# A change to a kernel

A Trainium2 kernel in raw Bass. Each change is traced through the code before it is run; then its result is given, and at the end why.

## The inputs

From the reference program:

~~~python
D_MODEL = 1024
BATCH = 1
SEQ = 2048
DEPTH = 2
CHUNK = 64
D_MIX = D_MODEL
HEAD_DIM = 64
ATT_WIDTH = D_MIX // 2
ATT_HEADS = ATT_WIDTH // HEAD_DIM
ATT_KV_HEADS = ATT_HEADS // 4
ATT_GROUP = ATT_HEADS // ATT_KV_HEADS
KV_WIDTH = ATT_KV_HEADS * HEAD_DIM
WINDOW = 128
WINDOW_CHUNKS = WINDOW // CHUNK
POOL_WIDTH = D_MIX // 4
POOL_WINDOWS = (2, 4, 8, 16)
POOL_GROUPS = len(POOL_WINDOWS)
POOL_GROUP_DIM = POOL_WIDTH // POOL_GROUPS
RET_WIDTH = D_MIX // 4
RET_HEADS = RET_WIDTH // HEAD_DIM
ROPE_BASE = 10000.0
IN_SIZES = (ATT_WIDTH, KV_WIDTH, KV_WIDTH, POOL_WIDTH, RET_WIDTH, RET_WIDTH, RET_WIDTH, RET_WIDTH)
D_IN = sum(IN_SIZES)
IN_SPLITS = [int(s) for s in np.cumsum(IN_SIZES)[:-1]]
N_EXPERTS = 32
N_EXPERT_GROUPS = 8
EXPERTS_PER_GROUP = N_EXPERTS // N_EXPERT_GROUPS
TOP_K = 2
D_EXPERT = D_MODEL // 2
EPS = 1e-6
kernel_name = "hybrid_swa_pool_retention_grouped_moe"
_drawn_inputs = setup_inputs
def setup_inputs(seed: int = 0) -> dict:
    key = jax.random.key(seed)
    ks = jax.random.split(key, 16)
    f32 = jnp.float32
    n = lambda k, shape, sc: jax.random.normal(k, shape, f32) * sc
    return {
        "x": n(ks[0], (BATCH, SEQ, D_MODEL), 1.0),
        "norm_mix": 1.0 + n(ks[1], (DEPTH, D_MODEL), 0.1),
        "w_in": n(ks[2], (DEPTH, D_MODEL, D_IN), D_MODEL ** -0.5),
        "q_norm": 1.0 + n(ks[3], (DEPTH, HEAD_DIM), 0.1),
        "k_norm": 1.0 + n(ks[4], (DEPTH, HEAD_DIM), 0.1),
        "sinks": n(ks[5], (DEPTH, ATT_HEADS), 0.5),
        "pool_w": n(ks[6], (DEPTH, POOL_GROUPS, POOL_GROUP_DIM, POOL_GROUP_DIM), POOL_GROUP_DIM ** -0.5),
        "pool_scale": 1.0 + n(ks[7], (DEPTH, POOL_WIDTH), 0.1),
        "w_out": n(ks[8], (DEPTH, D_MIX, D_MODEL), 0.5 * D_MIX ** -0.5),
        "norm_ffn": 1.0 + n(ks[9], (DEPTH, D_MODEL), 0.1),
        "router_w": n(ks[10], (D_MODEL, N_EXPERTS), D_MODEL ** -0.5),
        "router_b": n(ks[11], (N_EXPERTS,), 0.01),
        "w_gate": n(ks[12], (DEPTH, N_EXPERTS, D_MODEL, D_EXPERT), D_MODEL ** -0.5),
        "w_up": n(ks[13], (DEPTH, N_EXPERTS, D_MODEL, D_EXPERT), D_MODEL ** -0.5),
        "w_down": n(ks[14], (DEPTH, N_EXPERTS, D_EXPERT, D_MODEL), 0.5 * D_EXPERT ** -0.5),
    }
def setup_inputs(seed=0):
    import zlib
    import numpy as np
    out = dict(_drawn_inputs(seed))
    spreads = {}
    factors = {'sinks': 6.636}
    for name, (base, spread) in spreads.items():
        noise = np.random.default_rng([zlib.crc32(name.encode()), seed]).standard_normal(out[name].shape)
        drawn = base * np.exp(spread * noise) if base else spread * noise
        out[name] = __import__('jax').numpy.asarray(drawn.astype(out[name].dtype))
    for name, factor in factors.items():
        out[name] = (out[name] * factor).astype(out[name].dtype)
    return out
~~~

## The kernel

This version passes the check below. Parts that the changes do not touch are left out, as marked.

~~~python
from contextlib import ExitStack
import numpy as np
import concourse.bass as bass
from concourse import mybir
P = 128
SEQ, D, DEPTH = 2048, 1024, 2
TILES = SEQ // P
DC = D // P
DIN = 2048
HD = 64
QW, KVW, UW, RW = 512, 128, 256, 256
Q0, K0, V0 = 0, QW, QW + KVW
# ... lines 13 to 15 left out
NE, DE = 32, 512
FC = DE // P
NT = 168
NT1 = NT - P
WIDTHS = (112, 128, 144, NT)
ROUNDS = -(-SEQ // NT)
STRIDE = ROUNDS * NT
PADS = 256
EPS = 1e-6
BIG = 1e30
ARENA = 25024
WINDOWS = (2, 4, 8, 16)
# ... lines 28 to 33 stand in the diff
CONSTS = {}
_at = 0
for _name, _n in (("ident", P), ("before", P), ("ones", P), ("causal", P), ("pool_cur", 4 * P),
                  ("pool_first", 4 * P), ("pool_prev", 4 * P), ("gamma", 128), ("rev8", 8),
                  ("rev32", 32), ("slot0", 32), ("thr", ROUNDS), ("token", 1)):
# ... lines 39 to 41 left out
def constant_arrays():
    c = np.zeros((P, NCONST), np.float64)
    def put(name, a):
        at, n = CONSTS[name]
        c[:, at:at + n] = np.asarray(a, np.float64).reshape(P, n)
# ... lines 47 to 51 left out
    cur, first, prev = (np.zeros((P, 4, P)) for _ in range(3))
    for n, w in enumerate(WINDOWS):
        band = (j - i >= 0) & (j - i < w)
        cur[:, n] = band / w - (i == j)
# ... lines 56 to 72 left out
    at = (np.arange(SEQ) % P + 1)[:, None]
    scale = np.concatenate([gamma[None] ** at, gamma[None] ** -at * HD ** -0.5], 1)
# ... lines 75 to 79 left out
def small_parameters(norm_mix, norm_ffn, q_norm, k_norm, sinks, pool_w, pool_scale, router_w, router_b):
# ... lines 81 to 85 left out
    router = np.broadcast_to(router_w.reshape(DC, P, NE).transpose(1, 0, 2).reshape(1, P, DC * NE), (DEPTH, P, DC * NE))
    bias = np.broadcast_to(router_b.reshape(1, 1, NE), (DEPTH, P, NE))
# ... lines 88 to 90 left out
def program(nc, x, small, w_in, w_out, w_gate, w_up, w_down, consts_d, rot_d, pads_d, out):
    hrows = nc.dram_tensor("hrows", (SEQ + PADS, D), F32).ap()
    table = nc.dram_tensor("table", (NE * STRIDE, 2), I32).ap()
    with ExitStack() as ctx:
        def sb(name, cols, dt=F32):
            return ctx.enter_context(nc.sbuf_tensor(name, [P, cols], dt))
        def sem(name):
            return ctx.enter_context(nc.semaphore(name))
        bank = [ctx.enter_context(nc.psum_tensor(f"bank{i}", [P, 512], F32)) for i in range(8)]
        bA, bB, bC, bD, bE, bF, bIP0, bIP1 = bank
        bIP = [bIP0, bIP1]
        cst = sb("cst", NCONST)
        def const(name, p0=0, p1=P):
            at, n = CONSTS[name]
            return cst[p0:p1, at:at + n]
        ident, before, ones, causal = (const(n) for n in ("ident", "before", "ones", "causal"))
# ... lines 107 to 116 stand in the diff
        pw = par[:, 26:154].rearrange("p (j e) -> p j e", j=2)
        pscale = par[:, 154:156]
        rw = par[:, 156:412].rearrange("p (d e) -> p d e", d=DC)
        rb = par[:, 412:444]
        qgs = sb("qgs", 1)
        base = sb("base", 32)
        count = sb("count", 4)
        rounds = sb("rounds", 1, I32)
        tab0 = sb("tab0", 64, I32)
        tab1 = sb("tab1", 64, I32)
        counts = sb("counts", 32, I32)
        cur = [sb(f"cur{b}", 4, I32) for b in range(2)]
        rows_in = [sb(f"rows_in{b}", 2, I32) for b in range(2)]
# ... lines 130 to 186 stand in the diff
        proj_psum, proj_ready = sem("proj_psum"), sem("proj_ready")
        qk_ready, rope_ready, pe_qkrT = sem("qk_ready"), sem("rope_ready"), sem("pe_qkrT")
        qkT_ready, rT_ready, pe_scores = sem("qkT_ready"), sem("rT_ready"), sem("pe_scores")
        neg_max, exp_done, probs_ready = sem("neg_max"), sem("exp_done"), sem("probs_ready")
        inner_ready, pe_h2T, h2T_ready, pe_router = sem("inner_ready"), sem("pe_h2T"), sem("h2T_ready"), sem("pe_router")
        pe_ykv, kvd_read, ysq_ready, z_ready = sem("pe_ykv"), sem("kvd_read"), sem("ysq_ready"), sem("z_ready")
        exp_gate, silu_ready, yc_ready = sem("exp_gate"), sem("silu_ready"), sem("yc_ready")
        pe_pT, pT_ready, pe_lin, pool_ready = sem("pe_pT"), sem("pT_ready"), sem("pe_lin"), sem("pool_ready")
        pe_ycT, ycT_ready, pe_pv, attn_ready = sem("pe_ycT"), sem("ycT_ready"), sem("pe_pv"), sem("attn_ready")
        vw_ready = sem("vw_ready")
        pe_oproj, x_new = sem("pe_oproj"), sem("x_new")
        sumsq_2, h2n_ready = sem("sumsq_2"), sem("h2n_ready")
        exp_router, picks_ready, pe_rank = sem("exp_router"), sem("picks_ready"), sem("pe_rank")
        rank_read = sem("rank_read")
        slots_ready = sem("slots_ready")
        passed = sem("passed")
# ... lines 203 to 208 stand in the diff
        x_adds = sem("x_adds")
        targets_ready = sem("targets_ready")
        block = ctx.enter_context(nc.Block())
        def gu_at(f, k, w):
            n = 2 * f + k
            return (bC, bD, bE)[n // 3][:, (n % 3) * NT:(n % 3) * NT + w]
        def wait_alone(e, s, value):
            e.wait_ge(s, value)
            e.sem_inc(passed, 1)
# ... lines 218 to 227 left out
        def has_next(s):
            return not isinstance(s, int) or s < TILES - 1
# ... lines 230 to 235 left out
        def half_count(l, s, b):
            if isinstance(s, int):
# ... lines 238 to 242 left out
        def rows(t):
            return bass.ds(t * P, P)
        @block.sync
        def _(e):
# ... lines 247 to 249 left out
            with e.Fori(0, DEPTH) as l:
                h0 = e.snap(halves)
                def load_x(dst, full, t):
                    with e.If(l == 0):
                        e.dma_start(dst, x[rows(t), :]).then_inc(full, 16)
                    with e.Else():
                        e.dma_start(dst, out[rows(t), :]).then_inc(full, 16)
                def load_par():
                    e.dma_start(par[:, :], small[bass.ds(l, 1)].rearrange("o p n -> p (o n)")).then_inc(par_full, 16)
# ... lines 259 to 265 stand in the diff
                wait_alone(e, down_done, h0 * 2 + 2)
                with e.If(l == 0):
                    wait_alone(e, x_adds, 1)
                    for k in range(PADS // P):
                        e.dma_start(hrows[SEQ + k * P:SEQ + (k + 1) * P, :], h2n).then_inc(pad_rows, 16)
                        e.dma_start(out[SEQ + k * P:SEQ + (k + 1) * P, :], h2n).then_inc(pad_rows, 16)
                with e.Else():
                    load_par()
                    wait_alone(e, x_adds, h0 * 2 + 1)
                    e.dma_start(xf[0], out[rows(0), :]).then_inc(xf_full[0], 16)
                e.dma_start(win[:, 3], w_in[bass.ds(l, 1), :, 1536:2048].rearrange(
                    "o (d p) c -> p (o d) c", p=P)).then_inc(win_full[3], 16)
                def rest():
                    e.dma_start(wout[:, :, :], w_out[bass.ds(l, 1)].rearrange(
                        "o (d p) c -> p (o d) c", p=P)).then_inc(wout_full, 16)
                    e.dma_start(table.rearrange("(p n) k -> p (n k)", p=P),
                                pads_d.rearrange("(p n) k -> p (n k)", p=P)).then_inc(table_clear, 16)
                def step(s, b, front, back, tail):
                    t0 = l * TILES + s
                    if tail:
                        wait_alone(e, h2n_ready, t0 - 1)
# ... lines 287 to 293 stand in the diff
                        e.dma_start(rt[b].rearrange("p n h d -> p (n h d)"), rot_d[rows(s), :]).then_inc(rt_full[b], 16)
                        if back:
                            wait_alone(e, hn_ready, t0)
                        if has_next(s):
                            load_x(xf[1 - b], xf_full[1 - b], s + 1)
                        if tail:
                            wait_alone(e, x_stored, (t0 - 1) * 16)
                        load_x(xr[b], xr_full[b], s)
                    if front and not back:
                        rest()
# ... lines 304 to 321 stand in the diff
                with e.Fori(0, R) as r:
                    h = e.snap(halves)
                    wait_alone(e, x_adds, h * 2 + 1)
                    def expert(i, half, b):
                        n = h * 2 + i
                        slot = i * STRIDE + r * NT
                        wait_alone(e, gu_done, n * 2 + 2)
                        e.dma_start(tab0[:, :].rearrange("p (e k) -> p e k", k=2)[:, bass.ds(i, 1)].rearrange("p o k -> p (o k)"),
                                    table[bass.ds(slot, P), :]).then_inc(tab_full[b], 16)
                        e.dma_start(tab1[0:NT1, :].rearrange("p (e k) -> p e k", k=2)[:, bass.ds(i, 1)].rearrange("p o k -> p (o k)"),
# ... lines 332 to 341 stand in the diff
            e.wait_ge(x_stored, DEPTH * TILES * 16)
            e.wait_ge(h_stored, DEPTH * TILES * 16)
            e.wait_ge(table_clear, DEPTH * 16)
            e.wait_ge(pad_rows, PADS // P * 32)
        @block.gpsimd
        def _(e):
            e.memset(h2n, 0.0)
            for k in range(2):
                e.memset(v0w[k], 0.0)
                e.memset(upv[k], 0.0)
            e.memset(kTr, 0.0)
            e.drain().then_inc(x_adds, 1)
            halves = e.alloc_register("pool_halves")
            e.reg_mov(halves, 0)
            with e.Fori(0, DEPTH) as l:
                wait_alone(e, table_clear, (l + 1) * 16)
                def step(s, b, front, back, tail):
                    t0 = l * TILES + s
                    o = 1 - b
                    if back:
                        wait_alone(e, silu_ready, t0)
                        wait_alone(e, z_ready, t0)
                        e.tensor_tensor(yc.rearrange("p (j a e) -> p a j e", j=2, a=2), z,
                                        sg.rearrange("p (j a e) -> p a j e", j=2, a=2), ALU.mult).then_inc(yc_ready, 1)
                    if tail:
                        wait_alone(e, slots_ready, t0 - 1)
                        for k in range(2):
                            e.indirect_dma_start(
                                table, bass.IndirectOffsetOnAxis(ap=sloti[b][:, k:k + 1].bitcast(U32), axis=0),
                                pay[b][:, 2 * k:2 * k + 2], None).then_inc(slots_written, 16)
                    if front:
                        wait_alone(e, proj_ready, t0 * 4 + 3)
                        wait_alone(e, rt_full[b], half_count(l, s, b))
                        src = proj[b][:, RQ0:RQ0 + 512].rearrange("p (h k d) -> p h k d", h=8, k=2)
                        dst = rk.rearrange("p (h k d) -> p h k d", h=8, k=2)
# ... lines 377 to 387 left out
                        e.tensor_copy(upv[b][96:128, :], proj[b][96:128, U0:U0 + UW]).then_inc(rope_ready, 1)
# ... lines 389 to 393 left out
                        e.tensor_copy(v0w[o][64:128, :], proj[b][64:128, V0:V0 + KVW]).then_inc(vw_ready, 1)
                        e.drain()
                    if tail:
                        wait_alone(e, slots_written, (t0 - 1) * 32)
                        e.nop().then_inc(slots_free, 1)
# ... lines 399 to 403 left out
                with e.Fori(0, R):
# ... lines 405 to 407 left out
                    def gather(i, half, b):
                        wait_alone(e, tab_full[b], (h + half + 1) * 32)
# ... lines 410 to 414 left out
                        e.indirect_dma_start(xg[0:NT1, 1, :], None, hrows, bass.IndirectOffsetOnAxis(
                            ap=rows_in[b][0:NT1, 1:2].bitcast(U32), axis=0)).then_inc(gathered, 16)
# ... lines 417 to 419 left out
                    def add(n, b, following=None):
                        wait_alone(e, y_read, n * 4 + 1)
# ... lines 422 to 430 left out
                        e.drain().then_inc(x_adds, 1)
# ... lines 432 to 448 left out
        def _(e):
# ... lines 450 to 454 left out
            with e.Fori(0, DEPTH) as l:
                e.wait_ge(par_full, (l + 1) * 16)
                def sumsq_front(s, b):
                    e.wait_ge(xf_full[b], half_count(l, s, b))
                    a(squares, xf[b], ACT.Square, accum_out=stat[:, 0:1]).then_inc(sumsq_f, 1)
                sumsq_front(0, 0)
                def step(s, b, front, back, tail):
                    t0 = l * TILES + s
                    o = 1 - b
                    if back:
# ... lines 465 to 468 left out
                        a(kTr[:, :, o, :], bD[:, 0:256].rearrange("p (g n) -> p g n", g=2), ACT.Copy,
                          scale=kg).then_inc(qkT_ready, 1)
                        e.wait_ge(proj_ready, t0 * 4)
                        a(eg, proj[o][:, RG0:RG0 + RW], ACT.Exp, scale=-1.0).then_inc(exp_gate, 1)
                    if front:
# ... lines 474 to 477 left out
                        a(proj[b][:, 0:512], bIP0[:, :], ACT.Copy).then_inc(proj_ready, 1)
                    if back:
                        e.wait_ge(neg_max, t0)
                        for k in range(2):
                            for g in range(4):
                                n = 4 * k + g
                                a(pr[:, k, g], (bC, bD)[k][:, g * P:(g + 1) * P], ACT.Exp, bias=stat[:, 16 + n:17 + n],
                                  scale=1.0, accum_out=stat[:, 24 + n:25 + n])
                        a(stat[:, 40:48], stat[:, 32:40], ACT.Exp).then_inc(exp_done, 1)
                    if front:
                        e.wait_ge(proj_psum, t0 * 4 + 2)
                        a(proj[b][:, 512:1024], bIP1[:, :], ACT.Copy).then_inc(proj_ready, 1)
                    if tail:
                        e.wait_ge(pe_router, t0 - 1)
                        a(es, bA[:, 0:32], ACT.Exp, scale=-1.0).then_inc(exp_router, 1)
# ... lines 493 to 497 left out
                    if front:
                        e.wait_ge(proj_psum, t0 * 4 + 3)
                        a(proj[b][:, 1024:1536], bIP0[:, :], ACT.Copy).then_inc(proj_ready, 1)
                    if back:
                        e.wait_ge(pe_pT, t0)
                        for k in range(2):
                            a(prT[:, k].rearrange("p g n -> p (g n)"), (bC, bD)[k][:, :], ACT.Copy)
                        e.drain().then_inc(pT_ready, 1)
                        e.wait_ge(pe_lin, t0)
                        for j in range(2):
                            a(mixT[:, 4 + j], bB[:, j * P:(j + 1) * P], ACT.Copy, scale=pscale[:, j:j + 1])
                        e.drain().then_inc(pool_ready, 1)
                    if front:
                        e.wait_ge(proj_psum, t0 * 4 + 4)
                        a(proj[b][:, 1536:2048], bIP1[:, :], ACT.Copy).then_inc(proj_ready, 1)
                    if back:
                        e.wait_ge(pe_pv, t0)
                        a(mixT[:, 0:4].rearrange("p j n -> p (j n)"), bF[:, :], ACT.Copy).then_inc(attn_ready, 1)
                        e.wait_ge(x_new, t0 * 2)
                        a(squares, xr[o], ACT.Square, accum_out=stat[:, 4:5]).then_inc(sumsq_2, 1)
                steps(e, step)
# ... lines 519 to 549 stand in the diff
        def _(e):
            v = nc.vector
            e.nop().then_inc(rank_read, 1)
            e.nop().then_inc(slots_free, 2)
# ... lines 554 to 559 stand in the diff
                w = dst.shape[1]
                val, y, t = newton[:, 0:w], newton[:, 16:16 + w], newton[:, 32:32 + w]
                v.tensor_scalar(val, src, 1.0 / n, EPS, ALU.mult, ALU.add)
                e.drain()
                v.tensor_scalar(t.bitcast(I32), val.bitcast(I32), 1, None, ALU.logical_shift_right)
                e.drain()
                v.tensor_scalar(y.bitcast(I32), t.bitcast(I32), -1.0, float(0x5f3759df), ALU.mult, ALU.add)
                e.drain()
                for k in range(3):
                    v.tensor_tensor(t, y, y, ALU.mult)
                    e.drain()
                    v.scalar_tensor_tensor(out=t, in0=t, scalar=-0.5, in1=val, op0=ALU.mult, op1=ALU.mult)
                    e.drain()
                    v.scalar_tensor_tensor(out=dst if k == 2 else y, in0=t, scalar=1.5, in1=y, op0=ALU.add, op1=ALU.mult)
                    e.drain()
            def bc(ap, shape):
                return ap.to_broadcast(shape)
            def norm_front(l, s):
                e.wait_ge(sumsq_f, l * TILES + s + 1)
                rstd(stat[:, 1:2], stat[:, 0:1], D)
            e.wait_ge(consts_full, 16)
            with e.Fori(0, DEPTH) as l:
# ... lines 582 to 586 left out
                def hn_of(s, b):
                    norm_front(l, s)
                    v.tensor_scalar(hn, xf[b], stat[:, 1:2], None, ALU.mult).then_inc(hn_ready, 1)
# ... lines 590 to 595 left out
                e.wait_ge(x_adds, e.snap(halves) * 2 + 1)
                hn_of(0, 0)
                def step(s, b, front, back, tail):
# ... lines 599 to 602 left out
                    if back:
                        e.wait_ge(pe_qkrT, t0)
                        v.tensor_copy(rT.rearrange("p j n -> p (j n)"), bE[:, :]).then_inc(rT_ready, 1)
# ... lines 606 to 631 left out
                    if back:
# ... lines 633 to 637 left out
                        v.tensor_tensor(sg, eg, proj[o][:, RG0:RG0 + RW], ALU.mult).then_inc(silu_ready, 1)
# ... lines 639 to 643 left out
                        v.tensor_tensor(pr.rearrange("p a g n -> p (a g) n"), pr.rearrange("p a g n -> p (a g) n"),
                                        bc(stat[:, 24:32].unsqueeze(2), [P, 8, P]), ALU.mult).then_inc(probs_ready, 1)
# ... lines 646 to 660 left out
                    if back:
                        e.wait_ge(pe_ycT, t0)
                        v.tensor_copy(mixT[:, 6:8].rearrange("p j n -> p (j n)"), bE[:, 0:256]).then_inc(ycT_ready, 1)
# ... lines 664 to 683 left out
                    if back:
                        for k in range(2):
# ... lines 686 to 689 left out
                            v.tensor_tensor(xr[o][:, cols], xr[o][:, cols], bIP[k][:, :], ALU.add).then_inc(x_new, 1)
# ... lines 691 to 698 left out
                        v.tensor_scalar(h2n, xr[o], stat[:, 5:6], None, ALU.mult).then_inc(h2n_ready, 1)
# ... lines 700 to 708 left out
                def route(l, s, b):
# ... lines 710 to 738 left out
                    v.tensor_tensor(pick, oh1, oh2, ALU.add).then_inc(picks_ready, 1)
# ... lines 740 to 747 left out
                def place(l, s, b):
# ... lines 749 to 759 left out
                    v.tensor_tensor_reduce(junk, oh1, slots, 1.0, 0.0, ALU.mult, ALU.add, slotf[:, 0:1])
                    e.drain()
                    v.tensor_tensor_reduce(junk, oh2, slots, 1.0, 0.0, ALU.mult, ALU.add, slotf[:, 1:2])
                    e.drain().then_inc(rank_read, 1)
                    v.tensor_copy(sloti[b][:, :], slotf).then_inc(slots_ready, 1)
                v.tensor_copy(tok[:, :], bc(const("token"), [P, 2]))
                e.drain()
                steps(e, step)
                v.tensor_tensor(base[:, :], base[:, :], const("slot0"), ALU.subtract)
# ... lines 769 to 772 left out
                v.tensor_scalar(junk[:, 0:ROUNDS], const("thr"), count[:, 0:1], None, ALU.is_lt)
                e.drain()
                v.tensor_reduce(count[:, 1:2], junk[:, 0:ROUNDS], X, ALU.add)
                e.drain()
                v.tensor_copy(rounds[:, :], count[:, 1:2]).then_inc(rounds_ready, 1)
                R = read_rounds(e, l)
                with e.Fori(0, R):
                    h = e.snap(halves)
# ... lines 781 to 800 stand in the diff
        def _(e):
            halves = e.alloc_register("pe_halves")
            e.reg_mov(halves, 0)
            mm = nc.tensor.matmul
            def tr(dst, src, m=P):
                return nc.tensor.transpose(dst, src, ident[0:m, 0:m])
            e.wait_ge(consts_full, 16)
            with e.Fori(0, DEPTH) as l:
                e.wait_ge(y_read, e.snap(halves) * 8 + 1)
                e.wait_ge(par_full, (l + 1) * 16)
                def step(s, b, front, back, tail):
                    t0 = l * TILES + s
                    o = 1 - b
                    first = isinstance(s, int) and s == 1
                    def chunk(n, part=(0, DC)):
# ... lines 816 to 853 left out
                    if back:
                        e.wait_ge(qkT_ready, t0)
                        for g in range(2):
                            for c in range(2):
                                for a in range(2):
                                    ph = slice(64 * a, 64 * a + 64)
                                    q = qT[ph, g, c].rearrange("p j n -> p (j n)")
                                    at = (2 * g + c) * P
                                    dst = (bC, bD)[a]
# ... lines 863 to 886 left out
                    if back:
# ... lines 888 to 893 left out
                        for g in range(4):
                            ph = slice(64 * (g % 2), 64 * (g % 2) + 64)
                            dst = bB[ph, 256 + P * (g // 2):256 + P * (g // 2) + P]
# ... lines 897 to 905 left out
                        for a in range(2):
                            for j in range(2):
                                ph = slice(64 * a, 64 * a + 64)
                                dst = (bE, bF)[a][:, 64 * j:64 * j + 64]
# ... lines 910 to 930 left out
                    if back:
                        e.wait_ge(pT_ready, t0)
                        e.wait_ge(vw_ready, t0)
                        for a in range(2):
                            ph = slice(64 * a, 64 * a + 64)
                            for g in range(2):
                                for c in range(2):
                                    val = (v0w[o] if c == 0 else proj[o][:, V0:V0 + KVW])[:, 64 * g:64 * g + 64]
                                    dst = bF[ph, :].rearrange("p (j n) -> p j n", j=4)[:, 2 * g:2 * g + 2, 64 * c:64 * c + 64]
                                    i = mm(dst, val, prT[:, a, 2 * g + c], start=True, stop=True)
                        i.then_inc(pe_pv, 1)
                    if tail:
                        e.wait_ge(picks_ready, t0 - 1)
                        mm(bA[:, 32:64], before, pick, start=True, stop=True)
                        mm(bA[:, 64:96], ones, pick, start=True, stop=True).then_inc(pe_rank, 1)
# ... lines 946 to 970 left out
                with e.Fori(0, R) as r:
                    h = e.snap(halves)
                    seen = e.snap(r * NT)
                    def x_in(n, first, ks=range(4)):
                        if ks[0] == 0:
                            e.wait_ge(gathered, (n + 1) * 32)
                        for k in ks:
                            if k < 2 and not first:
                                e.wait_ge(y_read, (n - 1) * 4 + k)
                            if k >= 2:
                                e.wait_ge(xT_read, n * 4 + k - 1)
                            for j in range(2):
                                d = 2 * k + j
                                at = (bA, bB)[k % 2][:, j * NT:j * NT + NT]
                                tr(at[:, 0:P], xg[:, 0, d * P:(d + 1) * P])
                                i = tr(at[:, P:NT], xg[0:NT1, 1, d * P:(d + 1) * P], NT1)
                            i.then_inc(pe_xT, 1)
                    def y_out(n, ks=range(4)):
                        if ks[0] == 0:
                            e.wait_ge(yT_ready, n)
                        for k in ks:
                            if k >= 2:
                                wait_alone(e, y_read, (n - 1) * 4 + k)
                            m0, m = (0, P) if k < 2 else (P, NT1)
                            for j in range(4):
# ... lines 996 to 1032 stand in the diff
                    def expert(i, half, b):
# ... lines 1034 to 1049 stand in the diff
                    experts(e, expert)
                    y_out(h * 2 + NE)
                    e.reg_add(halves, halves, NE // 2)
_SMALL = ["norm_mix", "norm_ffn", "q_norm", "k_norm", "sinks", "pool_w", "pool_scale", "router_w", "router_b"]
def kernel(**inputs):
# ... lines 1055 to 1058 left out
    arrays = {"x": inputs["x"].reshape(SEQ, D), "small": small_parameters(*(inputs[n] for n in _SMALL))}
    arrays.update((name, inputs[name]) for name in ("w_in", "w_out", "w_gate", "w_up", "w_down"))
# ... lines 1061 to 1064 left out
    out = nc.dram_tensor("out", (SEQ + PADS, D), F32, kind="ExternalOutput").ap()
    program(nc, *args, out)
    r = run_bass_kernel_spmd(nc, [arrays], core_ids=[0]).results[0]["out"]
    return r[:SEQ].reshape(1, SEQ, D)
~~~

## The check

Each version is built for the chip and then run in the instruction-level simulator with its race detector on. The run must end, and the outputs must be finite and agree with the reference within bounds. A version can fail by a data race, a semaphore race, a deadlock, NaN or inf, wrong values, a read of memory that it has not written, or a refusal by the build. The simulator fills memory that was never written with NaN and refuses most reads of bytes that still belong to an earlier tile. The race detector takes semaphore waits and drains, with what follows from them, as order. Queue order serves between TensorE's matmuls and transposes, except in the row-tile case below; on another engine it does not order a compute instruction's write after an earlier compute instruction's read, whatever the distance. It also counts as data races, when nothing orders them, two engines on one PSUM bank and 32-partition quadrant, reads included; two matmuls from different row tiles of one tiling mode into one bank and quadrant; and two Pool instructions in which different Q7 cores both read or both write the same 16 partitions, the cores being counted from each operand's start partition. A wait on an engine's compute instruction covers its earlier compute instructions. Most reads of SBUF or PSUM bytes last written under another tensor's name are refused, padding included.

## Change 1, to the kernel above

~~~diff
--- before.py
+++ after.py
@@ -28,6 +28,7 @@
 F32 = mybir.dt.float32
 I32 = mybir.dt.int32
 U32 = mybir.dt.uint32
+F32R = mybir.dt.float32r
 ALU = mybir.AluOpType
 ACT = mybir.ActivationFunctionType
 X = mybir.AxisListType.X
@@ -107,10 +108,6 @@
         pool_cur = const("pool_cur").rearrange("p (g n) -> p g n", g=4)
         pool_first = const("pool_first").rearrange("p (g n) -> p g n", g=4)
         pool_prev = const("pool_prev").rearrange("p (g n) -> p g n", g=4)
-        wts = sb("wts", 24576)
-        win = wts[:, 0:16384].rearrange("p (n d c) -> p n d c", n=4, d=DC)
-        wout = wts[:, 16384:24576].rearrange("p (d c) -> p d c", d=DC)
-        wexp = wts[:, :].rearrange("p (b g n) -> p b g n", b=2, g=3)
         par = sb("par", 2 * DC + 2 + 8 + 128 + 2 + 256 + 32)
         gmix, gffn = par[:, 0:8], par[:, 8:16]
         qg, kg, sink = par[:, 16:17], par[:, 17:18], par[:, 18:26]
@@ -130,57 +127,67 @@
         stat = sb("stat", 64)
         newton = sb("newton", 48)
         tok = sb("tok", 2)
-        arena = sb("arena", ARENA)
-        used = {"mix": 0, "moe": 0}
-        def part(phase, n):
-            at = used[phase]
-            used[phase] = at + n
-            assert used[phase] <= ARENA, used
-            return arena[:, at:at + n]
-        xf = [part("mix", D) for _ in range(2)]
-        xr = [part("mix", D) for _ in range(2)]
-        hn, hT = part("mix", D), part("mix", D).rearrange("p (d n) -> p d n", d=DC)
-        proj = [part("mix", DIN) for _ in range(2)]
-        h2n, h2T = part("mix", D), part("mix", D).rearrange("p (d n) -> p d n", d=DC)
-        sq, qn, kn = part("mix", 640), part("mix", 512), part("mix", 256)
-        rk = part("mix", 512)
-        rtmp = part("mix", 1024).rearrange("p (n h d) -> p n h d", n=4, h=8)
-        rt = [part("mix", 512).rearrange("p (n h d) -> p n h d", n=2, h=8) for _ in range(2)]
-        qT = part("mix", 512).rearrange("p (g c j n) -> p g c j n", g=2, c=2, j=2)
-        kTr = part("mix", 512).rearrange("p (g r n) -> p g r n", g=2, r=2)
-        rT = part("mix", 512).rearrange("p (j n) -> p j n", j=4)
-        pr = part("mix", 1024).rearrange("p (a g n) -> p a g n", a=2, g=4)
-        prT = part("mix", 1024).rearrange("p (a g n) -> p a g n", a=2, g=4)
-        v0w = [part("mix", 128) for _ in range(2)]
-        upv = [part("mix", 256) for _ in range(2)]
-        iT = part("mix", 512).rearrange("p (h n) -> p h n", h=4)
-        dT = part("mix", 256).rearrange("p (j n) -> p j n", j=2)
-        state = [part("mix", 128).rearrange("p (j e) -> p j e", j=2) for _ in range(2)]
-        kv = part("mix", 128).rearrange("p (j e) -> p j e", j=2)
-        ysq, z = (part("mix", 256).rearrange("p (a j e) -> p a j e", a=2, j=2) for _ in range(2))
-        yc = part("mix", 256)
-        squares = part("mix", 512).bitcast(mybir.dt.bfloat16)
-        eg, sg = part("mix", 256), part("mix", 256)
-        mixT = part("mix", D).rearrange("p (d n) -> p d n", d=DC)
-        es, sc, bi, mb, mb2 = (part("mix", 32) for _ in range(5))
-        r32, oh1, oh2, pick, slots, junk = (part("mix", 32) for _ in range(6))
-        g2, g2n = part("mix", 16).rearrange("p (g k) -> p g k", g=8), part("mix", 16).rearrange("p (g k) -> p g k", g=8)
-        g8 = [part("mix", 8) for _ in range(6)]
-        slotf = part("mix", 2)
         sloti = [sb(f"sloti{b}", 2, I32) for b in range(2)]
         pay = [sb(f"pay{b}", 4, I32) for b in range(2)]
-        xg = part("moe", 2 * D).rearrange("p (k d) -> p k d", k=2)
-        xT = part("moe", DC * NT).rearrange("p (d n) -> p d n", d=DC)
-        sgm = part("moe", FC * NT).rearrange("p (f n) -> p f n", f=FC)
-        hTm = part("moe", FC * NT).rearrange("p (f n) -> p f n", f=FC)
-        yTs = part("moe", DC * NT).rearrange("p (d n) -> p d n", d=DC)
-        ysb = part("moe", 2 * D).rearrange("p (k d) -> p k d", k=2)
+        mix_memory = ExitStack()
+        wts = mix_memory.enter_context(nc.sbuf_tensor("wts", [P, 24576], F32))
+        win = wts[:, 0:16384].rearrange("p (n d c) -> p n d c", n=4, d=DC)
+        wout = wts[:, 16384:24576].rearrange("p (d c) -> p d c", d=DC)
+        arena = mix_memory.enter_context(nc.sbuf_tensor("arena", [P, ARENA], F32))
+        used = [0]
+        def part(n):
+            at = used[0]
+            used[0] = at + n
+            assert used[0] <= ARENA, used
+            return arena[:, at:at + n]
+        xf = [part(D) for _ in range(2)]
+        xr = [part(D) for _ in range(2)]
+        h2n = part(D)
+        hn, hT = part(D), part(D).rearrange("p (d n) -> p d n", d=DC)
+        proj = [part(DIN) for _ in range(2)]
+        h2T = part(D).rearrange("p (d n) -> p d n", d=DC)
+        sq, qn, kn = part(640), part(512), part(256)
+        rk = part(512)
+        rtmp = part(1024).rearrange("p (n h d) -> p n h d", n=4, h=8)
+        rt = [part(512).rearrange("p (n h d) -> p n h d", n=2, h=8) for _ in range(2)]
+        qT = part(512).rearrange("p (g c j n) -> p g c j n", g=2, c=2, j=2)
+        kTr = part(512).rearrange("p (g r n) -> p g r n", g=2, r=2)
+        rT = part(512).rearrange("p (j n) -> p j n", j=4)
+        pr = part(1024).rearrange("p (a g n) -> p a g n", a=2, g=4)
+        prT = part(1024).rearrange("p (a g n) -> p a g n", a=2, g=4)
+        v0w = [part(128) for _ in range(2)]
+        upv = [part(256) for _ in range(2)]
+        iT = part(512).rearrange("p (h n) -> p h n", h=4)
+        dT = part(256).rearrange("p (j n) -> p j n", j=2)
+        state = [part(128).rearrange("p (j e) -> p j e", j=2) for _ in range(2)]
+        kv = part(128).rearrange("p (j e) -> p j e", j=2)
+        ysq, z = (part(256).rearrange("p (a j e) -> p a j e", a=2, j=2) for _ in range(2))
+        yc = part(256)
+        squares = part(512).bitcast(mybir.dt.bfloat16)
+        eg, sg = part(256), part(256)
+        mixT = part(D).rearrange("p (d n) -> p d n", d=DC)
+        es, sc, bi, mb, mb2 = (part(32) for _ in range(5))
+        r32, oh1, oh2, pick, slots, junk = (part(32) for _ in range(6))
+        g2, g2n = part(16).rearrange("p (g k) -> p g k", g=8), part(16).rearrange("p (g k) -> p g k", g=8)
+        g8 = [part(8) for _ in range(6)]
+        slotf = part(2)
+        mix_memory.close()
+        w_raw = sb("w_raw", 12 * 1024).rearrange("p (u n) -> p u n", u=12)
+        w_hi = sb("w_hi", 12 * 1024, F32R).rearrange("p (u n) -> p u n", u=12)
+        xg = sb("xg", 2 * D).rearrange("p (k d) -> p k d", k=2)
+        ysb = sb("ysb", 2 * D).rearrange("p (k d) -> p k d", k=2)
+        yTs = sb("yTs", DC * NT).rearrange("p (d n) -> p d n", d=DC)
+        sgm = sb("sgm", FC * NT).rearrange("p (f n) -> p f n", f=FC)
+        hid = sb("hid", FC * NT).rearrange("p (f n) -> p f n", f=FC)
+        x_hi, x_lo = (sb(f"x_{n}", DC * NT, F32R).rearrange("p (d n) -> p d n", d=DC) for n in ("hi", "lo"))
+        hid_hi, hid_lo = (sb(f"hid_{n}", FC * NT, F32R).rearrange("p (f n) -> p f n", f=FC) for n in ("hi", "lo"))
+        w_lo = sb("w_lo", 12 * 1024, F32R).rearrange("p (u n) -> p u n", u=12)
         consts_full, pad_rows = sem("consts_full"), sem("pad_rows")
         par_full, wout_full = sem("par_full"), sem("wout_full")
         win_full = [sem(f"win_full{n}") for n in range(4)]
         xf_full, xr_full, rt_full = ([sem(f"{n}_full{b}") for b in range(2)] for n in ("xf", "xr", "rt"))
         x_stored, h_stored, table_clear = sem("x_stored"), sem("h_stored"), sem("table_clear")
-        w_full = [[sem(f"w_full{g}{b}") for b in range(2)] for g in range(3)]
+        w_full = [sem(f"w_full{g}") for g in range(3)]
         tab_full = [sem(f"tab_full{b}") for b in range(2)]
         slots_written, gathered, added = sem("slots_written"), sem("gathered"), sem("added")
         sumsq_f, hn_ready, pe_hnT, hT_ready = sem("sumsq_f"), sem("hn_ready"), sem("pe_hnT"), sem("hT_ready")
@@ -203,6 +210,8 @@
         slots_free = sem("slots_free")
         rounds_ready = sem("rounds_ready")
         gu_done, down_done = sem("gu_done"), sem("down_done")
+        hi_ready, lo_ready = sem("hi_ready"), sem("lo_ready")
+        first_half = sem("first_half")
         pe_xT, xT_read = sem("pe_xT"), sem("xT_read")
         pe_y, y_read = sem("pe_y"), sem("y_read")
         silu_done, hid_ready, yT_ready = sem("silu_done"), sem("hid_ready"), sem("yT_ready")
@@ -259,7 +268,7 @@
                 with e.If(l == 0):
                     e.dma_start(xf[0], x[rows(0), :]).then_inc(xf_full[0], 16)
                     load_par()
-                wait_alone(e, down_done, h0 * 2 + 1)
+                wait_alone(e, lo_ready, h0 * 24 + 9)
                 for n in range(3):
                     e.dma_start(win[:, n], w_in[bass.ds(l, 1), :, n * 512:(n + 1) * 512].rearrange(
                         "o (d p) c -> p (o d) c", p=P)).then_inc(win_full[n], 16)
@@ -287,7 +296,7 @@
                         e.dma_start(hrows[rows(s - 2), :], h2n).then_inc(h_stored, 16)
                     if isinstance(s, int) and s == TILES:
                         wait_alone(e, proj_psum, (l + 1) * TILES * 4)
-                        load_weights(0, 0)
+                        load_weights(0)
                     if front:
                         if tail:
                             wait_alone(e, rope_ready, t0 - 1)
@@ -304,18 +313,19 @@
                     if back:
                         wait_alone(e, x_new, t0 * 2)
                         e.dma_start(out[rows(s - 1), :], xr[1 - b]).then_inc(x_stored, 16)
-                def load_weights(i, b, n=None):
-                    for g in range(2):
-                        for k, w in enumerate((w_gate, w_up)):
-                            src = w[bass.ds(l, 1), bass.ds(i, 1), g * 512:(g + 1) * 512, :]
-                            e.dma_start(wexp[:, b, g, k * 2048:(k + 1) * 2048].rearrange("p (d f) -> p d f", d=4),
-                                        src.rearrange("o u (d p) f -> p (o u d) f", p=P)).then_inc(w_full[g][b], 16)
-                    if n is not None:
-                        wait_alone(e, down_done, n + 1)
-                    for k in range(2):
-                        src = w_down[bass.ds(l, 1), bass.ds(i, 1), k * 256:(k + 1) * 256, :]
-                        e.dma_start(wexp[:, b, 2, k * 2048:(k + 1) * 2048].rearrange("p (f c) -> p f c", f=2),
-                                    src.rearrange("o u (f p) c -> p (o u f) c", p=P)).then_inc(w_full[2][b], 16)
+                def load_weights(i, n=None):
+                    for g in range(3):
+                        if n is not None:
+                            wait_alone(e, lo_ready, n * 12 + 4 * g + 1)
+                        for k in range(2):
+                            if g < 2:
+                                src = (w_gate, w_up)[k][bass.ds(l, 1), bass.ds(i, 1), g * 512:(g + 1) * 512, :]
+                                dst = w_raw[:, 4 * g:4 * g + 4, 512 * k:512 * k + 512]
+                                e.dma_start(dst, src.rearrange("o u (d p) f -> p (o u d) f", p=P)).then_inc(w_full[g], 16)
+                            else:
+                                src = w_down[bass.ds(l, 1), bass.ds(i, 1), k * 256:(k + 1) * 256, :]
+                                e.dma_start(w_raw[:, 8 + 2 * k:10 + 2 * k],
+                                            src.rearrange("o u (f p) c -> p (o u f) c", p=P)).then_inc(w_full[g], 16)
                 steps(e, step)
                 R = read_rounds(e, l)
                 wait_alone(e, slots_written, (l + 1) * TILES * 32)
@@ -332,10 +342,9 @@
                                     table[bass.ds(slot + P, NT1), :]).then_inc(tab_full[b], 16)
                         if isinstance(i, int) and i == 0:
                             with e.If(r > 0):
-                                wait_alone(e, down_done, n + 1)
-                                load_weights(i, b)
+                                load_weights(i, n)
                         else:
-                            load_weights(i, b, n)
+                            load_weights(i, n)
                     experts(e, expert)
                     e.reg_add(halves, halves, NE // 2)
             wait_alone(e, x_adds, e.snap(halves) * 2 + 1)
@@ -519,31 +528,51 @@
                 R = read_rounds(e, l)
                 with e.Fori(0, R):
                     h = e.snap(halves)
-                    def y_out(n, b):
-                        e.wait_ge(x_adds, n)
-                        for k in range(4):
-                            e.wait_ge(pe_y, (n - 1) * 4 + k + 1)
-                            m = P if k < 2 else NT1
-                            a(ysb[0:m, k // 2, (k % 2) * 512:(k % 2) * 512 + 512], (bA, bB)[k % 2][0:m, :],
-                              ACT.Copy, scale=cur[b][0:m, 1 + 2 * (k // 2):2 + 2 * (k // 2)].bitcast(F32)).then_inc(y_read, 1)
+                    def y_out(n, b, k):
+                        if k == 0:
+                            e.wait_ge(x_adds, n)
+                        e.wait_ge(pe_y, (n - 1) * 4 + k + 1)
+                        m = P if k < 2 else NT1
+                        a(ysb[0:m, k // 2, (k % 2) * 512:(k % 2) * 512 + 512], (bA, bB)[k % 2][0:m, :],
+                          ACT.Copy, scale=cur[b][0:m, 1 + 2 * (k // 2):2 + 2 * (k // 2)].bitcast(F32)).then_inc(y_read, 1)
+                    def high(n, u0, u1):
+                        for u in range(u0, u1):
+                            if u % 4 == 0:
+                                e.wait_ge(w_full[u // 4], (n + 1) * 32)
+                            a(w_hi[:, u], w_raw[:, u], ACT.Copy).then_inc(hi_ready, 1)
+                    high(h * 2, 0, 8)
                     def expert(i, half, b):
                         n = h * 2 + i
-                        if isinstance(i, int) and i == 0:
+                        first, last = (isinstance(i, int) and i == k for k in (0, NE - 1))
+                        if first:
                             e.wait_ge(targets_ready, e.snap(turns) + 1)
+                            high(n, 8, 12)
                         else:
-                            y_out(n, 1 - b)
+                            high(n, 8, 10)
+                            y_out(n, 1 - b, 0)
+                            y_out(n, 1 - b, 1)
+                            high(n, 10, 11)
+                            y_out(n, 1 - b, 2)
+                            high(n, 11, 12)
+                            y_out(n, 1 - b, 3)
+                        if not last:
+                            e.wait_ge(first_half, n + 1)
+                            high(n + 1, 0, 4)
                         e.wait_ge(gu_done, n * 2 + 5)
                         a(sgm[:, 0:2], bC[:, 0:3 * NT].rearrange("p (k n) -> p k n", n=NT)[:, 0::2], ACT.Silu).then_inc(silu_done, 1)
                         a(sgm[:, 2], gu_at(2, 0, NT), ACT.Silu).then_inc(silu_done, 1)
                         e.wait_ge(gu_done, n * 2 + 6)
                         a(sgm[:, 3], gu_at(3, 0, NT), ACT.Silu).then_inc(silu_done, 1)
+                        if not last:
+                            high(n + 1, 4, 8)
                         e.wait_ge(down_done, n + 3)
                         for k, bk in enumerate((bF, bIP0, bIP1)):
                             m = 3 if k < 2 else 2
                             a(yTs[:, 3 * k:3 * k + m].rearrange("p d n -> p (d n)"), bk[:, 0:m * NT], ACT.Copy)
                         e.drain().then_inc(yT_ready, 1)
                     experts(e, expert)
-                    y_out(h * 2 + NE, 1)
+                    for k in range(4):
+                        y_out(h * 2 + NE, 1, k)
                     e.reg_add(halves, halves, NE // 2)
                     e.reg_add(turns, turns, 1)
         @block.vector
@@ -554,6 +583,7 @@
             e.nop().then_inc(gu_done, 4)
             e.nop().then_inc(down_done, 2)
             e.nop().then_inc(y_read, 1)
+            e.nop().then_inc(lo_ready, 9)
             halves = e.alloc_register("dve_halves")
             e.reg_mov(halves, 0)
             def rstd(dst, src, n):
@@ -781,20 +811,41 @@
                     def x_in(n):
                         for k in range(4):
                             e.wait_ge(pe_xT, n * 4 + k + 1)
-                            v.tensor_tensor(xT[:, 2 * k:2 * k + 2], (bA, bB)[k % 2][:, 0:2 * NT].rearrange("p (d n) -> p d n", d=2),
-                                            bc(gffn[:, 2 * k:2 * k + 2].unsqueeze(2), [P, 2, NT]), ALU.mult).then_inc(xT_read, 1)
+                            bk = (bA, bB)[k % 2]
+                            v.tensor_tensor(x_hi[:, 2 * k:2 * k + 2], bk[:, 0:2 * NT].rearrange("p (d n) -> p d n", d=2),
+                                            bc(gffn[:, 2 * k:2 * k + 2].unsqueeze(2), [P, 2, NT]), ALU.mult)
+                            e.drain()
+                            for j in range(2):
+                                d = 2 * k + j
+                                v.scalar_tensor_tensor(out=x_lo[:, d], in0=bk[:, j * NT:j * NT + NT], scalar=gffn[:, d:d + 1],
+                                                       in1=x_hi[:, d], op0=ALU.mult, op1=ALU.subtract)
+                            e.drain().then_inc(xT_read, 1)
+                    def low(n, u0, u1):
+                        for u in range(u0, u1):
+                            e.wait_ge(hi_ready, n * 12 + u + 1)
+                            v.tensor_tensor(w_lo[:, u], w_raw[:, u], w_hi[:, u], ALU.subtract).then_inc(lo_ready, 1)
+                    def hidden(f0, f1, up):
+                        v.tensor_tensor(hid[:, f0:f1], sgm[:, f0:f1], up, ALU.mult)
+                        v.tensor_tensor(hid_hi[:, f0:f1], sgm[:, f0:f1], up, ALU.mult)
+                        e.drain()
+                        v.tensor_tensor(hid_lo[:, f0:f1], hid[:, f0:f1], hid_hi[:, f0:f1], ALU.subtract).then_inc(hid_ready, 1)
                     x_in(h * 2)
+                    low(h * 2, 0, 8)
                     def expert(i, half, b):
                         n = h * 2 + i
+                        last = isinstance(i, int) and i == NE - 1
+                        low(n, 8, 12)
+                        if not last:
+                            low(n + 1, 0, 4)
                         e.wait_ge(silu_done, n * 3 + 1)
-                        v.tensor_tensor(hTm[:, 0], sgm[:, 0], gu_at(0, 1, NT), ALU.mult).then_inc(hid_ready, 1)
+                        hidden(0, 1, gu_at(0, 1, NT).unsqueeze(1))
                         e.wait_ge(silu_done, n * 3 + 2)
-                        v.tensor_tensor(hTm[:, 1:3], sgm[:, 1:3], bD[:, 0:3 * NT].rearrange("p (k n) -> p k n", n=NT)[:, 0::2],
-                                        ALU.mult).then_inc(hid_ready, 1)
+                        hidden(1, 3, bD[:, 0:3 * NT].rearrange("p (k n) -> p k n", n=NT)[:, 0::2])
                         e.wait_ge(silu_done, n * 3 + 3)
-                        v.tensor_tensor(hTm[:, 3], sgm[:, 3], gu_at(3, 1, NT), ALU.mult).then_inc(hid_ready, 1)
-                        if not (isinstance(i, int) and i == NE - 1):
+                        hidden(3, 4, gu_at(3, 1, NT).unsqueeze(1))
+                        if not last:
                             x_in(n + 1)
+                            low(n + 1, 4, 8)
                     experts(e, expert)
                     e.reg_add(halves, halves, NE // 2)
         @block.tensor
@@ -996,37 +1047,43 @@
                                 d = 4 * (k % 2) + j
                                 i = tr((bA, bB)[k % 2][0:m, j * P:(j + 1) * P], yTs[:, d, m0:m0 + m])
                             i.then_inc(pe_y, 1)
-                    def hidden(b, f, k, d, w):
-                        lhs = wexp[:, b, d // 4, k * 2048 + d % 4 * 512 + f * P:k * 2048 + d % 4 * 512 + f * P + P]
+                    def mm3(dst, lhs, rhs_hi, rhs_lo, start, stop):
+                        mm(dst, w_hi[lhs], rhs_hi, start=start, stop=False, skip_group_check=True)
+                        mm(dst, w_hi[lhs], rhs_lo, start=False, stop=False, skip_group_check=True)
+                        return mm(dst, w_lo[lhs], rhs_hi, start=False, stop=stop, skip_group_check=True)
+                    def hidden(f, k, d, w):
+                        lhs = (slice(None), d, slice(k * 512 + f * P, k * 512 + f * P + P))
                         start = d == 0 and k == 0 and f != 1
-                        return mm(gu_at(f, k, w), lhs, xT[:, d, 0:w], start=start, stop=(d == DC - 1), skip_group_check=True)
+                        return mm3(gu_at(f, k, w), lhs, x_hi[:, d, 0:w], x_lo[:, d, 0:w], start, d == DC - 1)
                     e.wait_ge(y_read, h * 8 + 1)
                     x_in(h * 2, True)
-                    def products(i, n, half, b, w):
+                    def products(i, n, w):
                         first, last = (isinstance(i, int) and i == k for k in (0, NE - 1))
                         for d in range(4):
                             for k in range(2):
                                 for f in range(FC):
-                                    hidden(b, f, k, d, w)
+                                    j = hidden(f, k, d, w)
+                            if d == 3:
+                                j.then_inc(first_half, 1)
                             if not first and d >= 1:
                                 y_out(n, ((0, 1), (2,), (3,))[d - 1])
-                        wait_alone(e, w_full[1][b], (h + half + 1) * 32)
+                        wait_alone(e, lo_ready, n * 12 + 17)
                         for f in range(FC):
                             for k in range(2):
                                 for d in range(4, DC):
-                                    j = hidden(b, f, k, d, w)
+                                    j = hidden(f, k, d, w)
                             if f >= 2:
                                 j.then_inc(gu_done, 1)
                         if not last:
                             x_in(n + 1, isinstance(i, int), (0, 1))
-                        wait_alone(e, w_full[2][b], (h + half + 1) * 32)
+                        wait_alone(e, lo_ready, n * 12 + 21)
                         for f in range(FC):
                             if f != 2:
                                 wait_alone(e, hid_ready, n * 3 + (1, 2, 2, 3)[f])
                             for d in range(DC):
-                                lhs = wexp[:, b, 2, f * D + d * P:f * D + d * P + P]
+                                lhs = (slice(None), 8 + f, slice(d * P, d * P + P))
                                 dst = (bF, bIP0, bIP1)[d // 3][:, (d % 3) * NT:(d % 3) * NT + w]
-                                j = mm(dst, lhs, hTm[:, f, 0:w], start=(f == 0 and d % 3 == 0), stop=(f == FC - 1), skip_group_check=True)
+                                j = mm3(dst, lhs, hid_hi[:, f, 0:w], hid_lo[:, f, 0:w], f == 0 and d % 3 == 0, f == FC - 1)
                             if f < 2 and not last:
                                 x_in(n + 1, False, (f + 2,))
                         j.then_inc(down_done, 1)
@@ -1034,16 +1091,16 @@
                         n = h * 2 + i
                         def at_width(k):
                             if k == len(WIDTHS) - 1:
-                                products(i, n, half, b, NT)
+                                products(i, n, NT)
                                 return
                             with e.If(tokens <= seen + WIDTHS[k]):
-                                products(i, n, half, b, WIDTHS[k])
+                                products(i, n, WIDTHS[k])
                             with e.Else():
                                 at_width(k + 1)
                         e.wait_ge(xT_read, n * 4 + 4)
-                        wait_alone(e, w_full[0][b], (h + half + 1) * 32)
+                        wait_alone(e, lo_ready, n * 12 + 13)
                         if isinstance(i, int) and i == 0:
-                            products(i, n, half, b, NT)
+                            products(i, n, NT)
                         else:
                             tokens = e.value_load(counts[0:1, bass.ds(i, 1)], min_val=0, max_val=SEQ)
                             at_width(0)
~~~

### Trace

1. Hunks in order.
- F32R name is added.
- `wts`, `wexp` and the two-phase `part` go. `wts` and `arena` move into `mix_memory`, which is closed. Then `w_raw`, `w_hi`, `xg`, `ysb`, `yTs`, `sgm`, `hid`, `x_hi`, `x_lo`, `hid_hi`, `hid_lo`, `w_lo` are allocated over the same bytes.
- `w_full` loses its second index. `hi_ready`, `lo_ready` and `first_half` are new.
- Sync: the `win` reload wait and `load_weights` with `lo_ready` thresholds.
- ACT: `high` rounds weights into `w_hi`; `y_out` runs per k.
- DVE: `lo_ready` +9; `x_in`, `low` and `hidden` make hi/lo pairs.
- PE: `mm3`, three matmuls per product; waits on `lo_ready`.

2. Space in words per partition. Mix: 24576 + 25024 = 49600. MoE: 3·12288 = 36864; `xg` and `ysb` 4096; `yTs`, `x_hi`, `x_lo` 4032; `sgm`, `hid`, `hid_hi`, `hid_lo` 2688; total 47680. The overlay is smaller than what it covers, and the old total was the same 49600, so space is fine.

3. Which mix bytes does the overlay cover, placed in allocation order? `w_raw` 0..12288 is exactly `win[:,0:3]`. `w_hi` 12288..24576 is `win[:,3]` and `wout`. In arena offsets: `xg` 0..2048 (`xf`), `ysb` 2048..4096 (`xr`), `yTs` 4096..5440 (`h2n`, part of `hn`), `sgm` ..6112, `hid` ..6784, `x_hi` ..8128, `x_lo` ..9472, `hid_hi` ..10144, `hid_lo` ..10816, `w_lo` 10816..23104. The mix side: `h2T` ends at 12288, `qT` at 16768, `kTr` 16768..17280, `prT` ends at 19840, `v0w` 19840..20096, `upv` 20096..20608, `state` 21376..21632. So `w_lo` lies over `kTr`, both `v0w`, both `upv` and `state`. In the old layout the MoE parts took 2048+1344+672+672+1344+2048 = 8128 words, ending inside `proj`, so these buffers survived the experts.

4. Weight pipeline, sync side. `lo_ready` starts at 9 and gains 12 per expert. The load for expert n, group g, waits 12n+4g+1 = 9+12(n-1)+4(g+1): the last `low` on that group for n-1. n=0, g=2 gives 9, met at once. `low` waits for `hi_ready`, so ACT's reads are covered too. The load before the rounds, `load_weights(0)`, waits all `proj_psum` of the layer, the last reads of `win`. Closed.

5. PE thresholds: 12n+13, +17, +21 equal 9+12n+4, +8, +12. These match groups 0, 1, 2. `w_full[u // 4] >= (n + 1) * 32` matches two DMAs of 16 per expert, and the next load of a group cannot start before that group's `low`. Closed.

6. Are `w_hi` and `w_lo` overwritten under PE? `high(n + 1, 0, 4)` waits `first_half` n+1, put on the last d=3 matmul; `high(n + 1, 4, 8)` follows `gu_done` 2n+6 = 4+2(n+1); `high(n, 8, ..)` follows ACT's `down_done` wait of n-1. `low` waits on the matching `hi_ready`, hence on the same facts. DVE's earlier reads of each group of `w_hi` precede PE's `lo_ready` wait for that group, so `first_half`, `gu_done` and `down_done` carry them. No race there.

7. Does the interleave deadlock? At expert 1, ACT does units 8 and 9 of n=1, then y k=0,1; PE's `y_out(n,(0,1))` comes after d=1, needing only group 0. `y_out` k=2 needs `y_read` of k=0, which ACT gives after units 8, 9, loaded once expert 0's group 2 was subtracted. `first_half` fires before PE's `y_out` 3. DVE's `low(n+1,0,4)` needs ACT's `high(n+1,0,4)`, which waits PE only. Each wait leads to earlier work.

8. `mm3` accumulation: the first matmul carries `start`, the other two add. `bD` is first written by f=2, k=0 with `start`, and f=1 finds its bits clear; the Trainium skill's PSUM page says such a write overwrites and sets, so the second and third products add. Rounding into F32R is done by the ACT and DVE writes, and hi·hi + hi·lo + lo·hi keeps accuracy near fp32. Both operands of each matmul are F32R. In `x_in`, a drain stands between the `x_hi` write and its read, and `xT_read` sits on a drain after the bank reads. `hidden` likewise drains before `hid_lo`.

9. Layer 0 entry: does ACT write `w_hi` units 4..7 over `wout` before output projection is done? `read_rounds` follows `rounds_ready`, issued by DVE after its last `x_new`, which adds the projection's banks. Ordered. The `xr` stores against `ysb` depend on Pool lines left out.

10. Layer 1 entry. Sync waits `lo_ready` h0·24+9, all `low` of 2·h0 experts, then `down_done` before `win[:, 3]`. Writes over the experts' buffers are ordered. What of buffers which the mix phase reads without fully rewriting? Pool's initial lines are

   `e.memset(v0w[k], 0.0)`, `e.memset(upv[k], 0.0)`, `e.memset(kTr, 0.0)`

   and they stand before `with e.Fori(0, DEPTH) as l`. After the loop opens, only `wait_alone(e, table_clear, ...)` precedes `def step`. They run once, for layer 0.

11. Follow the rewrites at layer 1. `upv`: the printed write is `e.tensor_copy(upv[b][96:128, :], ...)`; rows 0..95 have only the memset. `v0w`: the printed write `v0w[o][64:128, :]` at tile s feeds tile s+1's buffer. Tile 0 (b=0) writes `v0w[1]`; `v0w[0]` rows 64..127, tile 0's own previous chunk, would come from tile 15 of layer 0, or the memset. `kTr[:, :, o, :]` at tile 0 fills r=0 only, and r=1 holds the previous tile's keys.

12. Who reads them? PE's `val = (v0w[o] if c == 0 else ...)[:, 64 * g:64 * g + 64]` takes all 128 partitions. At layer 1, s=1, o=0, it reads `v0w[0]` rows 64..127. Those bytes were last written by `v.tensor_tensor(w_lo[:, u], ...)`: arena 19840 is `w_lo` word 9024, unit 8, rewritten for every expert. Under layer 0 the bytes were the memset's. Zero probabilities would not help, because the read itself is refused. The `kTr` and `upv` reads are in lines left out.

13. Could an omitted line rewrite `v0w[0]` rows 64..127 each layer? Lines 377-387 and 389-393 are not printed. The visible one-time memset of whole buffers is the only seed shown, and the diff adds none inside the layer loop.

14. Weighing. The new pipeline's counts, drains and banks close. The fault is that `w_lo` covers mix state initialised only once, so at layer 1's first tile the attention matmuls would read bytes last written under `w_lo`. It holds on every schedule. A wrong-value outcome would come only if that read were not refused; a build refusal over float32r is a small residue. Forecast: a refused stale read in the second layer.

Verdict before the run: it reads memory that it has not written, or goes out of bounds (chance of passing: 12 in 100).

### Result

The version read memory that it had not written, or went out of bounds.

~~~text
RuntimeError: Attempt to read data for sbuf tensor arena (id: 27) accessed memory that's potentially conflicting with
  - w_lo (line 97, 
~~~

## Trying a fix

Steps 10 to 12 found this: arena (id 27) is the tensor read, and w_lo, its entry cut at "line 97", holds the conflicting bytes. The kTr, v0w and upv zeros need writing per layer. DVE can do so after x_adds, before hn_ready releases the layer's consumers.

~~~diff
--- before.py
+++ after.py
@@ -356,8 +356,4 @@
         def _(e):
             e.memset(h2n, 0.0)
-            for k in range(2):
-                e.memset(v0w[k], 0.0)
-                e.memset(upv[k], 0.0)
-            e.memset(kTr, 0.0)
             e.drain().then_inc(x_adds, 1)
             halves = e.alloc_register("pool_halves")
@@ -610,4 +606,5 @@
             e.wait_ge(consts_full, 16)
             with e.Fori(0, DEPTH) as l:
+                e.wait_ge(x_adds, e.snap(halves) * 2 + 1)
                 e.wait_ge(par_full, (l + 1) * 16)
                 v.tensor_scalar(qgs[:, :], qg, HD ** -0.5, None, ALU.mult)
@@ -624,5 +621,8 @@
                                         bc(gmix[:, 4 * k:4 * k + 4].unsqueeze(2), [P, 4, P]), ALU.mult)
                     e.drain().then_inc(hT_ready, 1)
-                e.wait_ge(x_adds, e.snap(halves) * 2 + 1)
+                for k in range(2):
+                    v.memset(v0w[k], 0.0)
+                    v.memset(upv[k], 0.0)
+                v.memset(kTr, 0.0)
                 hn_of(0, 0)
                 def step(s, b, front, back, tail):
~~~

The x_adds wait follows the last expert's w_lo reads; hn_ready puts the zeros before the tile-0 projection, hence before Pool's copies and ACT's kTr writes. That wait now heads the DVE layer, so a state reset likely in its left-out lines also follows the w_lo reads. It needs no later DVE work, so no deadlock appears. The risk is another overlaid buffer with a one-time seed or unordered access in left-out lines. Chance of passing: 80 in 100.

The patched version passed the check.

The pass bears out that zeroing `kTr`, `v0w` and `upv` per layer, together with the earlier `x_adds` wait, suffices; it does not show which was read first or that each of the three needed it, and the patched version was not run on a chip. The zeroing cures the fault, and the overlay stays whole. The earlier `x_adds` wait rests on a guess at a left-out reset of `state` and was not tested alone; it gives up overlap between DVE's first lines of a layer and the last expert's tail. That `hn_ready` holds back the projection rests on left-out PE lines. No other printed place needs mending.

## Why change 1 failed

The deciding rule is the check's: most reads of bytes last written under another tensor's name are refused. Before the change the `moe` parts took 8128 words of `arena` and ended inside `proj`, so what `kTr`, `v0w` and `upv` held, the zeros written once before the layer loop and layer 0's own writes over parts of them, outlived the experts. Whether a chip would compute wrong values depends on masking and coefficients in lines left out: unclear, not run.

The trace in hindsight. Steps 3 and 10 to 12 decided it. One clause of step 7 is false: `high(n + 1, 0, 4)` does not wait for PE only, since at its first unit it also waits for `w_full[0]`, whose load follows `low` on group 0 of expert n. That is earlier work too, so the step's conclusion stands. Step 12 follows `v0w[0]`, but the message does not say which of the three buffers was read first; `kTr` is as open a candidate. Steps 9, 12 and 13 rested partly on left-out lines, and for `v0w[0]` by itself step 13's doubt stays open. Step 3 also lists `state` under `w_lo`; the patched version leaves it there, adds no zeroing of it and passes, so it needed no new seed.

To carry over. When a change lays new tensors over the memory of an earlier phase inside a layer loop, list every buffer there that is initialised once before the loop or only partly rewritten per pass, and check by offsets that none is covered. Those covered bytes that a pass reads before it writes them have to be initialised again in each pass, after the last access under the new tensors and before their first use.
